# A change to a kernel

A Trainium2 kernel in raw Bass. Each change is traced through the code before it is run; then its result is given, and at the end why.

## The inputs

From the reference program:

~~~python
D_MODEL = 1024
BATCH = 1
SEQ = 512
DEPTH = 2
HEAD_DIM = 64
ROT_DIM = HEAD_DIM // 4
ROPE_THETA = 500000.0
NORM_EPS = 1e-6
Q_BLOCK = 128
D_FF = 2816
SB_HEADS = 4
NSA_HEADS = 8
NSA_GROUPS = 2
NSA_HPG = NSA_HEADS // NSA_GROUPS
NSA_CMP_LEN = 32
NSA_CMP_STRIDE = 16
NSA_CMP_HIDDEN = 2 * HEAD_DIM
NSA_SEL_LEN = 64
NSA_SEL_N = 16
NSA_WINDOW = 512
NSA_FORCED_SCORE = 1.0e4
DSA_HEADS = 4
DSA_IDX_HEADS = 8
DSA_IDX_DIM = 32
DSA_IDX_ROT = DSA_IDX_DIM // 4
DSA_TOPK = 256
SB_W = SB_HEADS * HEAD_DIM
NSA_QW = NSA_HEADS * HEAD_DIM
NSA_KVW = NSA_GROUPS * HEAD_DIM
DSA_QW = DSA_HEADS * HEAD_DIM
IN_WIDTHS = (SB_W, SB_W, SB_W,
             NSA_QW, NSA_KVW, NSA_KVW, NSA_KVW, NSA_KVW, NSA_KVW, NSA_KVW, 3 * NSA_HEADS,
             DSA_QW, HEAD_DIM, HEAD_DIM, DSA_IDX_HEADS * DSA_IDX_DIM, DSA_IDX_DIM, DSA_IDX_HEADS)
D_IN = sum(IN_WIDTHS)
DEPTH_2 = 1
HEADS_PER_GROUP = 8
DILATED_GROUPS = ((128, 1), (512, 4), (2048, 16))
N_GROUPS = len(DILATED_GROUPS)
def setup_inputs(seed=0):
    out = dict(first_inputs(seed))
    for name, value in second_inputs(seed + 1).items():
        if name != "x":
            out[name + "_2"] = value
    return out
def setup_inputs(seed=0):
    import zlib
    import numpy as np
    out = dict(_drawn_inputs(seed))
    spreads = {}
    factors = {'ffn1_norm': 2.922,
     'nsa_q_norm': 8.0,
     'nsa_k_norm': 8.0,
     'dsa_q_norm': 8.0,
     'dsa_k_norm': 8.0,
     'ffn2_norm': 4.012,
     'b_glu_2': 24.033,
     'b_conv_ln_2': 24.805,
     'rel_bias_table_2': 8.0,
     'g_pre_mix_2': 8.0,
     'b_dw_2': 31.689,
     'g_conv_ln_2': 8.0,
     'b_conv_out_2': 37.349,
     'g_post_mix_2': 8.0,
     'g_pre_ffn_2': 7.27,
     'g_post_ffn_2': 8.0}
    for name, (base, spread) in spreads.items():
        noise = np.random.default_rng([zlib.crc32(name.encode()), seed]).standard_normal(out[name].shape)
        drawn = base * np.exp(spread * noise) if base else spread * noise
        out[name] = jnp.asarray(drawn.astype(out[name].dtype))
    for name, factor in factors.items():
        out[name] = (out[name] * factor).astype(out[name].dtype)
    return out
~~~

## The kernel

This version passes the check below. Parts that the changes do not touch are left out, as marked.

~~~python
import math
import itertools
from contextlib import ExitStack
import numpy as np
import concourse.bass as bass
from concourse import mybir
P = 128
F32 = mybir.dt.float32
F32R = mybir.dt.float32r
ALU = mybir.AluOpType
ACT = mybir.ActivationFunctionType
AX = mybir.AxisListType
D, S, L = 1024, 512, 2
KD = D // P
# ... lines 15 to 20 left out
UNIT = 8 * P
SLOTS = 4
AHEAD = 3
GATE_UNITS, GATE_SLOTS = 16, 2
FFN_UNITS = 2 * FT + KD * 3
HD, G, SB_H = 64, 2, 4
STRIDE, NC = 16, 32
IDX_D = 32
# ... lines 29 to 31 left out
NG, NH2, CW = 3, 8, 31
CU = S + CW - 1
BW = 640
B2_WIDTHS = dict(b_value=KD, b_gate=KD, b_dw=KD, w_dw=KD * CW, g_ln=KD, b_ln=KD, b_conv_out=KD, g_post_mix=KD, g_post_ffn=KD)
B2 = {n: (sum(list(B2_WIDTHS.values())[:i]), w) for i, (n, w) in enumerate(B2_WIDTHS.items())}
B2_COLS = sum(B2_WIDTHS.values())
SBUF_END = 229344
class Place:
    def __init__(self, nc, start):
        self.nc, self.at, self.most = nc, start, start
    def tensor(self, name, cols, dtype=F32):
        t = self.nc.alloc_sbuf_tensor_at(name, [P, cols], dtype, offset=self.at)
        self.at += -(-cols * 4 // 32) * 32
        assert self.at <= 229368, (name, self.at)
        return t
def program(nc, A, out, layers=L, dumps=()):
    n_units = A["units"].shape[0]
    fixed = Place(nc, 16512)
# ... lines 50 to 52 left out
    h_hi = fixed.tensor("h_hi", KD * S, F32R)
    h_lo = fixed.tensor("h_lo", KD * S, F32R)
    raw = [fixed.tensor(f"unit_raw{s}", UNIT) for s in range(SLOTS)]
    w_hi, w_lo = [], []
    for i in range(SLOTS):
        if i == GATE_SLOTS:
            w_idle_at = fixed.at
        w_hi.append(fixed.tensor(f"unit_hi{i}", UNIT, F32R))
        w_lo.append(fixed.tensor(f"unit_lo{i}", UNIT, F32R))
    cst = fixed.tensor("constants", A["constants"].shape[1])
    gains = fixed.tensor("gains", A["gains"].shape[1])
# ... lines 64 to 69 stand in the diff
    ident, ones = cst[:, 0:P], cst[:, P:2 * P]
    inv_d_sq = cst[:, 2 * P:3 * P]
    inv_d = inv_d_sq[:, 0:1]
    arena = fixed.at
# ... lines 74 to 83 left out
    o_lo = part3.tensor("o_lo", KD * S, F32R)
    m_hi = part3.tensor("m_hi", KD * S, F32R)
    m_lo = part3.tensor("m_lo", KD * S, F32R)
# ... lines 87 to 119 left out
    cmp_t, gate_z = idle.tensor("cmp_t", 256), idle.tensor("gate_z", S)
# ... lines 121 to 146 left out
    b2 = nc.alloc_sbuf_tensor_at("block2_columns", [P, B2_COLS], F32, offset=SBUF_END - B2_COLS * 4)
# ... lines 148 to 152 left out
    u_conv = blk.tensor("u_conv", KD * CU)
    merge = Place(nc, blk.at)
    m_lo2 = merge.tensor("m_lo2", KD * S, F32R)
    ya = nc.alloc_sbuf_tensor_at("ya", [P, KD * S], F32, offset=merge.at)
    m_hi2 = merge.tensor("m_hi2", KD * S, F32R)
    c_hi_at = merge.at
# ... lines 159 to 165 stand in the diff
    o_hi2 = split_o.tensor("o_hi2", 4 * S, F32R)
    v2 = blk.tensor("v2", TB * NG * 512)
    qk = [blk.tensor(f"qk{i}", 6 * S) for i in range(2)]
# ... lines 169 to 173 left out
    y_mix = nc.alloc_sbuf_tensor_at("y_mix", [P, KD * S], F32, offset=c_hi_at)
    x_kept = nc.dram_tensor("x_kept", (P, KD * S), F32, kind="Internal").ap()
    gates_kept = nc.dram_tensor("gates_kept", (GATE_UNITS, P, S), F32, kind="Internal").ap()
    bias_once = nc.dram_tensor("bias_once", (NG * NH2, BW), F32, kind="Internal").ap()
    bias_dram = nc.dram_tensor("bias_rows", (NG * NH2, P * BW), F32, kind="Internal").ap()
    def bc(name, i):
        return b2[:, B2[name][0] + i:B2[name][0] + i + 1]
    def tile(t, k, n=S):
        return t[:, k * n:(k + 1) * n]
    bank = [nc.alloc_psum_tensor(f"bank{i}", [P, S], F32) for i in range(8)]
# ... lines 184 to 188 left out
    unit_hi, unit_lo, unit_used = sem("unit_hi_done"), sem("unit_lo_done"), sem("unit_used")
    arrived, released = sem("arrived"), sem("released")
    passed = sem("passed")
    gate_sent = sem("gate_sent")
    stored, x_final, x_final_pool = sem("stored"), sem("x_final"), sem("x_final_pool")
    bias_made, bias_stored = sem("bias_made"), sem("bias_stored")
    bias_in = [sem(f"bias_in{i}") for i in range(2)]
    s = {}
    for n in ("gains_in bias_tab_in bias_mm bias_out_a bias_out_v glu qk_out o_out conv job_parts mean centred c_norm c_val c_hi c_lo ya_out x_post y_norm "
              "sq_summed stat_sum stat_std stat_rs stat_diag rstd h_f32 h_hi h_lo "
              "dve_step x_val x_hi x_lo pad sb_out v_out t_out turned roped small_out hid cmp_mm cmp_keys cmp_turned mixer_in zn head_sum head_std gates vcb_zero x_sent x_back gate_z ab_scaled sig_in0 sig_in1 "
              "job_red job_sc job_exp job_tr job_pv pt_out ring_in ring_out o_part gate up sig_ab rs_out hid_n hid_tr split_hi split_lo coef cmp_scaled sb_z sb_sp sb_c sb_w sb_o sb_d sb_zm sb_abs sb_e sb_ln idx_acc "
              "cmp_exp cmp_sub merged_o o_hi o_lo o_tr sig branches part_sum m_val m_hi m_lo "
              "silu prod act_hi act_lo x_new sq zeroed ssq_add").split():
        s[n] = sem(n)
# ... lines 204 to 206 left out
    def fence(e, f):
        e.drain().then_inc(arrived, 1)
        if e is nc.gpsimd:
            e.wait_ge(arrived, 4 * f + 4)
            e.sem_inc(passed, 1)
# ... lines 212 to 214 left out
        e.sem_inc(passed, 1)
    def split_hi(act, r, u):
        act.wait_ge(raw_full[u % SLOTS], 16 * (r + u // SLOTS + 1))
        if not isinstance(r, int) or r * SLOTS + u >= SLOTS:
            act.wait_ge(unit_used, SLOTS * r + u - (SLOTS - 1) + 1)
        nc.scalar.activation(w_hi[u % SLOTS][:], raw[u % SLOTS][:], ACT.Copy).then_inc(unit_hi, 1)
    def split_lo(dve, r, u):
        dve.wait_ge(unit_hi, SLOTS * r + u + 1)
        nc.vector.tensor_tensor(w_lo[u % SLOTS][:], raw[u % SLOTS][:], w_hi[u % SLOTS][:].bitcast(F32),
                                ALU.subtract).then_inc(unit_lo, 1)
    def three(out_ap, w_h, w_l, r_h, r_l, first, last):
        nc.tensor.matmul(out_ap, w_h, r_h, start=first, stop=False)
        nc.tensor.matmul(out_ap, w_h, r_l, start=False, stop=False)
        return nc.tensor.matmul(out_ap, w_l, r_h, start=False, stop=last)
    def unit_product(pe, r, u, dst, hi, lo, k0=0, n=8, first=True, last=True, late=None, each=None):
        pe.wait_ge(unit_lo, SLOTS * r + u + 1)
        for k in range(n):
            w = slice(k * P, (k + 1) * P)
            if late is not None and k == n - 1:
                pe.wait_ge(late, n)
            if each is not None:
                pe.wait_ge(each, k + 1)
            mm = three(dst, w_hi[u % SLOTS][:, w], w_lo[u % SLOTS][:, w], tile(hi, k0 + k), tile(lo, k0 + k),
                       first and k == 0, last and k == n - 1)
        mm.then_inc(unit_used, 1)
    SPREAD_AT = 5
    def unit_part(pe, r, u, dst, first, end):
        if first == 0:
            pe.wait_ge(unit_lo, SLOTS * r + u + 1)
        for k in range(first, end):
            w = slice(k * P, (k + 1) * P)
            mm = three(dst[:], w_hi[u % SLOTS][:, w], w_lo[u % SLOTS][:, w], tile(h_hi, k), tile(h_lo, k), k == 0, k == KD - 1)
        if end == KD:
            mm.then_inc(unit_used, 1)
# ... lines 249 to 255 left out
    def sum_pe(pe):
        pe.wait_ge(consts_loaded, 16)
        for b in range(TB):
            mm = nc.tensor.matmul(bank[7][:, b:b + 1], ssq[:, b * P:(b + 1) * P], inv_d, start=True, stop=True)
        mm.then_inc(s["stat_sum"], 1)
# ... lines 261 to 275 left out
    def stats_dve(dve, use):
        dve.wait_ge(s["stat_std"], use + 1)
        nc.vector.reciprocal(tiny[:, 4:4 + TB], tiny[:, 0:TB]).then_inc(s["stat_rs"], 1)
        dve.wait_ge(s["stat_rs"], use + 1)
        for b in range(TB):
            nc.vector.tensor_scalar(diag[:, b * P:(b + 1) * P], ident, tiny[:, 4 + b:5 + b], None,
                                    ALU.mult).then_inc(s["stat_diag"], 1)
        dve.wait_ge(s["rstd"], use + 1)
    def scaled_hi(act, xk, hk, gain):
        nc.scalar.activation(hk, xk, ACT.Copy, scale=gain).then_inc(s["h_hi"], 1)
# ... lines 286 to 289 left out
    def ffn_pe(pe, f, r, post=False):
# ... lines 291 to 336 left out
    def ffn_act(act, f, r, g=None, last=False):
# ... lines 338 to 363 left out
    def ffn_dve(dve, f, r, g=None, last=False):
# ... lines 365 to 369 left out
        dve.sem_inc(s["x_new"], 2)
# ... lines 371 to 420 left out
            nc.gpsimd.tensor_tensor(ssq[:], ssq[:], sq[m % 2][:], ALU.add).then_inc(s["ssq_add"], 1)
# ... lines 422 to 424 left out
    def natural_unit(pe, r, u, banks, k0, nk, cols, first, last, read=None):
# ... lines 426 to 603 left out
    def mix1_dve(dve, f, r):
# ... lines 605 to 643 left out
        for u in range(32):
# ... lines 645 to 667 left out
            for c in range(3):
                for pair, at in enumerate((14, 15)):
# ... lines 670 to 675 left out
                    for b in blocks:
                        last = normalise(4 * c + b, zn[b], every, n, gn[:, c * 512:c * 512 + n * HD],
                                         cos16[:, b * 16:(b + 1) * 16], sin16[:, b * 16:(b + 1) * 16])
                        if c == 2:
                            link(last)
                            last = rope(zn[b][:, 128:512], every, 12, IDX_D, 4, cos8[:, b * 8:(b + 1) * 8], sin8[:, b * 8:(b + 1) * 8])
# ... lines 682 to 732 left out
        b, at = divmod(q, JOBS)
        uses = [("turn", *tile_of(q))] if tile_of(q) else []
# ... lines 735 to 757 left out
    gate_pieces, gate_end, at = {}, {0: -1}, 24 + GATE_FIRST
# ... lines 759 to 790 left out
    def mix2_pe(pe, f, r):
# ... lines 792 to 807 left out
        def turn(n, kb):
            pe.wait_ge(s["job_exp"], 4 * n + 4)
            dst = ring(("turn", n, kb))
            for c in range(4):
                mm = nc.tensor.transpose(dst[:, c * P:(c + 1) * P], prob[n % 2][:, c * S + kb * P:c * S + (kb + 1) * P], ident)
            mm.then_inc(s["ring_in"], 1)
# ... lines 814 to 840 left out
        def index(b, h):
            n, rows = (b + 1) * P, slice(32 * (h % 4), 32 * (h % 4) + 32)
            nc.tensor.matmul(ring(("index", b, h))[:, 0:n], heads_t[rows, (9 + h // 4) * S + b * P:(9 + h // 4) * S + (b + 1) * P],
                             heads_t[rows, 11 * S:11 * S + n], start=True, stop=True).then_inc(s["ring_in"], 1)
# ... lines 845 to 955 left out
            nc.scalar.activation(qk_hi_tile(t), tile(heads_t, t), ACT.Copy).then_inc(s["split_hi"], 1)
# ... lines 957 to 971 left out
                src = arrives(("turn", *tile_of(q)))
# ... lines 973 to 1099 left out
                dve.sem_inc(s["o_out"], 1)
# ... lines 1101 to 1122 left out
            nc.vector.tensor_tensor(tile(qk_lo, t), tile(heads_t, t), qk_hi_tile(t).bitcast(F32), ALU.subtract).then_inc(s["split_lo"], 1)
        dve.wait_ge(s["split_hi"], 10)
        nc.vector.tensor_tensor(kc_lo[:], kc_t[:], kc_hi[:].bitcast(F32), ALU.subtract).then_inc(s["split_lo"], 1)
# ... lines 1126 to 1181 left out
    def mix3_act(act, f, r, gn_col, l):
        def gates_in(m):
            if m == 0:
                act.wait_ge(gate_sent, 16 * GATE_UNITS * l + 16 * GATE_UNITS)
            act.dma_start(sig_ab[m % 2][:].rearrange("p (e t) -> p e t", e=2),
                          gates_kept[2 * m:2 * m + 2].rearrange("e p t -> p e t")).then_inc(s[f"sig_in{m % 2}"], 16)
# ... lines 1188 to 1208 left out
            nc.scalar.activation(tile(m_hi, m), val[0][:], ACT.Copy).then_inc(s["m_hi"], 1)
# ... lines 1210 to 1229 left out
        dve.sem_inc(s["x_new"], 2)
# ... lines 1231 to 1233 left out
            nc.vector.tensor_tensor(tile(o_lo, t), tile(o_t, t), tile(o_hi, t).bitcast(F32), ALU.subtract).then_inc(s["o_lo"], 1)
# ... lines 1235 to 1250 left out
            nc.vector.tensor_tensor(sig_c[m % 3][:], sig_c[m % 3][:], branch_bank(m, 2)[:], ALU.mult).then_inc(s["branches"], 1)
# ... lines 1252 to 1254 left out
            nc.vector.tensor_tensor(val[0][:], part[0][:], sig_c[m % 3][:], ALU.add).then_inc(s["m_val"], 1)
            dve.wait_ge(s["m_hi"], m + 1)
            nc.vector.tensor_tensor(tile(m_lo, m), val[0][:], tile(m_hi, m).bitcast(F32), ALU.subtract).then_inc(s["m_lo"], 1)
# ... lines 1258 to 1266 left out
                nc.vector.tensor_tensor(x[:, a], x[:, a], bank[3 + t % 2][:], ALU.add).then_inc(s["x_new"], 1)
# ... lines 1268 to 1272 left out
    def bias_rows_pe(pe):
        pe.wait_ge(s["bias_tab_in"], 32)
        for g in range(NG):
# ... lines 1276 to 1278 left out
            nc.tensor.matmul(bank[2 * g + 1][0:NH2, 0:P], lhs, hot[:, 512:BW], start=True, stop=True).then_inc(s["bias_mm"], 1)
    def bias_loads_act(act):
        act.dma_start(bias_tab[0:33, :], A["bias_table"]).then_inc(s["bias_tab_in"], 16)
        act.dma_start(one_hot[0:33, :], A["bias_one_hot"]).then_inc(s["bias_tab_in"], 16)
    def bias_rows_act(act):
        for g in range(NG):
            act.wait_ge(s["bias_mm"], g + 1)
            row = bias_row[0:NH2, g * BW:(g + 1) * BW]
            nc.scalar.activation(row[:, 0:512], bank[2 * g][0:NH2, :], ACT.Copy)
            nc.scalar.activation(row[:, 512:BW], bank[2 * g + 1][0:NH2, 0:P], ACT.Copy).then_inc(s["bias_out_a"], 1)
    def bias_rows_pool(pool):
        for g in range(NG):
            pool.wait_ge(s["bias_out_a"], g + 1)
            pool.dma_start(bias_once[g * NH2:(g + 1) * NH2], bias_row[0:NH2, g * BW:(g + 1) * BW]).then_inc(bias_made, 16)
    def bias_copies_pool(pool, l):
        n = NG * NH2 // L
        pool.wait_ge(bias_made, 16 * NG)
        rows = bias_once[bass.ds(n * l, n)].unsqueeze(1).to_broadcast([n, P, BW])
# ... lines 1297 to 1302 stand in the diff
    def job2(n):
        return n // 8, n // 4, n % 4
    def qk_tile(p, h, i):
        return slice(64 * (h % 2), 64 * (h % 2) + 64), qk[p % 2], i * S
    def blk1_pe(pe, f, r):
        pe.wait_ge(s["h_lo"], 2)
# ... lines 1309 to 1368 left out
        def slot(p, t):
            if 0 <= t - 2 < 8:
                pv(8 * p + t - 2)
            if t < 8:
                sc(8 * p + t)
            if 0 <= t - 1 < 8:
                tr(8 * p + t - 1)
        for p in range(PAIRS):
            for i in range(6):
                u = 28 + 6 * p + i
                pe.wait_ge(s["v_out"], 3 * TB)
                if 6 * p + i >= 2:
                    pe.wait_ge(s["qk_out"], 6 * p + i - 1)
                pe.wait_ge(unit_lo, SLOTS * r + u + 1)
                for k in range(KD):
                    w = slice(k * P, (k + 1) * P)
                    mm = three(bank[i % 2][:], w_hi[u % SLOTS][:, w], w_lo[u % SLOTS][:, w], tile(h_hi, k), tile(h_lo, k),
                               k == 0, k == KD - 1)
                    if k == 3 and p > 0:
                        slot(p - 1, 2 * i)
# ... lines 1389 to 1396 stand in the diff
        stats_act(act, 0, eps_col[:, 0:1])
        for u in range(12):
            split_hi(act, r, u + AHEAD)
            if u >= 8:
                act.wait_ge(unit_used, SLOTS * r + u + 1 + 1)
                for k in (2 * u - 16, 2 * u - 15):
                    act.wait_ge(s["h_f32"], k + 1)
                    nc.scalar.activation(tile(h_hi, k), val[k % 2][:], ACT.Copy).then_inc(s["h_hi"], 1)
            if u % 4 == 3:
                g = u // 4
                act.wait_ge(s["stat_rs"], 1)
                act.wait_ge(unit_used, SLOTS * r + u + 1 + 1)
# ... lines 1409 to 1412 left out
        for u in range(12, 28):
            c, j = divmod(u - 12, 2)
            split_hi(act, r, u + AHEAD)
            if j == 1:
                act.wait_ge(unit_used, SLOTS * r + u + 1 + 1)
# ... lines 1418 to 1420 left out
        def slot(p, t):
            if not 1 <= t <= 8:
                return
            n = 8 * p + t - 1
            b = n % 4
            (c0, c1, c2), width = spans(b)
            act.wait_ge(s["job_red"], n + 1)
            if n >= 1:
                act.wait_ge(s["job_tr"], n)
            nc.scalar.activation(prob2[:, 0:width], neg_s2[:, 0:width], ACT.Exp, scale=-1.0, bias=neg_m2[:, n:n + 1],
                                 accum_out=den2[:, n:n + 1]).then_inc(s["job_exp"], 1)
            act.wait_ge(s["job_tr"], n + 1)
            if n >= 1:
                act.wait_ge(s["job_pv"], n)
            for g, (at, w) in enumerate((c0, c1, c2)):
                a = nc.scalar.activation(prob_t2[:, at:at + w], bank[5 + g][:, 0:w], ACT.Copy)
            a.then_inc(s["pt_out"], 1)
        for p in range(PAIRS):
            for i in range(6):
                u = 28 + 6 * p + i
                split_hi(act, r, u + AHEAD)
                if p > 0:
                    slot(p - 1, 2 * i)
                act.wait_ge(unit_used, SLOTS * r + u + 1 + 1)
                if p >= 2 and i == 0:
                    act.wait_ge(s["job_pv"], 8 * (p - 1))
                nc.scalar.activation(qk[p % 2][:, i * S:(i + 1) * S], bank[i % 2][:], ACT.Copy,
# ... lines 1448 to 1455 stand in the diff
        nc.vector.tensor_copy(ssq[:], bank[6][:]).then_inc(s["rs_out"], 1)
        dve.wait_ge(s["rs_out"], 1)
        def normalised(k):
            if k >= 2:
                dve.wait_ge(s["h_lo"], k - 1)
            g = 3 * L * KD + k
            nc.vector.scalar_tensor_tensor(out=val[k % 2][:], in0=tile(x, k), scalar=gains[:, g:g + 1], in1=ssq[:],
                                           op0=ALU.mult, op1=ALU.mult).then_inc(s["h_f32"], 1)
        def normalised_lo(k):
            dve.wait_ge(s["h_hi"], k + 1)
            nc.vector.tensor_tensor(tile(h_lo, k), val[k % 2][:], tile(h_hi, k).bitcast(F32), ALU.subtract).then_inc(s["h_lo"], 1)
        taps = [(c, k) for c in range(KD) for k in range(CW)]
        at = [0]
        def convolve(count, tiles):
            while count > 0 and at[0] < len(taps) and taps[at[0]][0] < tiles:
                c, k = taps[at[0]]
                u0 = c * CU
                w = bc("w_dw", c * CW + k)
                if at[0] > 0:
                    dve.wait_ge(s["conv"], at[0])
                if k == 0:
                    dve.wait_ge(s["glu"], c + 1)
                    ins = nc.vector.tensor_scalar(val[0][:], u_conv[:, u0:u0 + S], w, bc("b_dw", c), ALU.mult, ALU.add)
                else:
                    dst = val[0][:] if k < CW - 1 else u_conv[:, u0 + CW - 1:u0 + CU]
                    ins = nc.vector.scalar_tensor_tensor(out=dst, in0=u_conv[:, u0 + k:u0 + k + S], scalar=w, in1=val[0][:],
                                                         op0=ALU.mult, op1=ALU.add)
                ins.then_inc(s["conv"], 1)
                at[0] += 1
                count -= 1
# ... lines 1486 to 1504 left out
        def slot(p, t):
            if 0 <= t - 2 < 8:
                n = 8 * p + t - 2
                _, h, b = job2(n)
                dve.wait_ge(s["job_pv"], n + 1)
                nc.vector.reciprocal(rden2[:, n:n + 1], den2[:, n:n + 1]).then_inc(s["dve_step"], 1)
                dve.wait_ge(s["dve_step"], n + 1)
                nc.vector.tensor_scalar(o2[:, b * 512 + h * HD:b * 512 + (h + 1) * HD], o_bank, rden2[:, n:n + 1], None,
                                        ALU.mult).then_inc(s["o_out"], 1)
            if t < 8:
                n = 8 * p + t
                _, h, b = job2(n)
                dve.wait_ge(s["job_sc"], n + 1)
                dve.wait_ge(bias_in[h % 2], 16 * 3 * (h // 2 + 1))
                if n >= 1:
                    dve.wait_ge(s["job_exp"], n)
                for g, (c0, w) in enumerate(spans(b)[0]):
                    off = (256, 768, 1280)[g]
                    ins = nc.vector.tensor_tensor_reduce(out=neg_s2[:, c0:c0 + w], in0=bank[2 + g][:, 0:w],
                                                         in1=bias_t[h % 2][:, off - w:off], scale=-1.0, scalar=3e38,
                                                         op0=ALU.add, op1=ALU.min, accum_out=neg_m3[:, g:g + 1])
                ins.then_inc(s["job_parts"], 1)
                dve.wait_ge(s["job_parts"], n + 1)
                nc.vector.tensor_reduce(neg_m2[:, n:n + 1], neg_m3[:, 0:3], AX.X, ALU.min).then_inc(s["job_red"], 1)
                dve.wait_ge(s["job_red"], n + 1)
        for p in range(PAIRS):
            for i in range(6):
                u = 28 + 6 * p + i
                split_lo(dve, r, u + AHEAD)
                for half in range(2):
# ... lines 1535 to 1543 stand in the diff
        pool.wait_ge(bias_stored, 16 * L)
        for h in range(NH2):
            if h >= 2:
                pool.wait_ge(s["job_red"], 4 * (h - 1))
            for g in range(NG):
                src = bias_dram[g * NH2 + h][P - 1:P - 1 + P * (BW - 1)].rearrange("(a w) -> a w", w=BW - 1)
# ... lines 1550 to 1636 stand in the diff
            if m >= 2:
                act.wait_ge(s["sq_summed"], m - 1)
            nc.scalar.activation(sq[m % 2][:], tile(y_mix, m), ACT.Square).then_inc(s["sq"], 1)
        stats_act(act, 1, eps_col[:, 0:1], bank[5])
        for k in range(KD):
            act.wait_ge(s["x_post"], k + 1)
            g = (3 * L + 1) * KD + k
            scaled_hi(act, tile(x, k), tile(h_hi, k), gains[:, g:g + 1])
            if k >= 2:
                act.wait_ge(s["sq_summed"], KD - 1 + k - 1)
# ... lines 1647 to 1654 stand in the diff
            nc.vector.tensor_tensor(tile(o_lo2, t), bank[t % 2][:], tile(o_hi2, t).bitcast(F32), ALU.subtract).then_inc(s["o_lo"], 1)
        dve.wait_ge(s["mean"], 1)
# ... lines 1657 to 1665 stand in the diff
                    dve.wait_ge(s["c_lo"], k - 1)
                nc.vector.scalar_tensor_tensor(out=val[k % 2][:], in0=u_conv[:, k * CU + CW - 1:(k + 1) * CU],
                                               scalar=bc("g_ln", k), in1=bank[6][:], op0=ALU.mult, op1=ALU.mult).then_inc(s["c_norm"], 1)
            if k >= 1:
# ... lines 1670 to 1696 stand in the diff
                if k >= 2:
                    dve.wait_ge(s["x_post"], k - 1)
                nc.vector.scalar_tensor_tensor(out=val[k % 2][:], in0=tile(y_mix, k), scalar=bc("g_post_mix", k), in1=bank[6][:],
                                               op0=ALU.mult, op1=ALU.mult).then_inc(s["y_norm"], 1)
# ... lines 1701 to 1703 left out
    def blk2_pool(pool, f):
        fence(pool, f)
        nc.gpsimd.memset(ssq[:], 0.0).then_inc(s["ssq_add"], 2)
        sum_squares(pool)
        for k in range(KD):
            pool.wait_ge(s["y_norm"], k + 1)
            nc.gpsimd.tensor_tensor(tile(x, k), tile(x, k), val[k % 2][:], ALU.add).then_inc(s["x_post"], 1)
# ... lines 1711 to 1725 left out
    PER_LAYER, PHASES = 52, 5
    R2, F2 = L * PER_LAYER, L * PHASES
    with nc.Block() as block:
        @block.sync
        def _(sp):
# ... lines 1731 to 1738 left out
            with sp.Fori(1, n_units // SLOTS) as r:
                for q in range(SLOTS):
                    sp.wait_ge(unit_lo, SLOTS * r + q - (SLOTS - 1))
# ... lines 1742 to 1750 left out
        def _(pe):
            pe.sem_inc(unit_used, 1)
            bias_rows_pe(pe)
            with pe.Fori(0, L) as l:
                r, f = l * PER_LAYER, l * PHASES
                ffn_pe(pe, f, r)
                mix1_pe(pe, f + 1, r + 17)
                mix2_pe(pe, f + 2, r + 25)
# ... lines 1759 to 1766 stand in the diff
            bias_rows_act(act)
            act.wait_ge(gains_loaded, 16)
            for m in range(KD):
                act.wait_ge(loaded[m // 2], 16)
                scaled_hi(act, tile(x, m), tile(h_hi, m), gains[:, m:m + 1])
                if m >= 3:
                    act.wait_ge(s["ssq_add"], m - 2)
                nc.scalar.activation(sq[m % 2][:] if m else ssq[:], tile(x, m), ACT.Square).then_inc(s["sq"], 1)
# ... lines 1775 to 1778 left out
            with act.Fori(0, L) as l:
                r, f = l * PER_LAYER, l * PHASES
                ffn_act(act, f, r, 3 * KD * l + KD)
                mix1_act(act, f + 1, r + 17, l)
                mix2_act(act, f + 2, r + 25, l)
# ... lines 1784 to 1791 stand in the diff
            nc.vector.memset(eps_col[:, 1:2], LN_EPS)
            dve.wait_ge(gains_loaded, 16)
            for m in range(KD):
                dve.wait_ge(loaded[m // 2], 16)
                scaled_lo(dve, tile(x, m), tile(h_hi, m), tile(h_lo, m), gains[:, m:m + 1], m + 1)
                if m == 1:
                    split_lo(dve, 0, 0)
                if m >= 1:
                    dve.wait_ge(s["sq"], m + 1)
                    if m >= 2:
                        dve.wait_ge(s["ssq_add"], m - 1)
                    nc.vector.tensor_tensor(ssq[:], ssq[:], sq[m % 2][:], ALU.add).then_inc(s["ssq_add"], 1)
# ... lines 1804 to 1806 left out
            with dve.Fori(0, L) as l:
                r, f = l * PER_LAYER, l * PHASES
                ffn_dve(dve, f, r, 3 * KD * l + KD)
                mix1_dve(dve, f + 1, r + 17)
                mix2_dve(dve, f + 2, r + 25)
# ... lines 1812 to 1819 stand in the diff
            with pool.Fori(0, L) as l:
                f = l * PHASES
                ffn_pool(pool, f)
# ... lines 1823 to 1833 left out
def whole_units(w):
    return column_tiles(w).reshape(-1, P, UNIT)
def gate_up_units(w):
    return w.reshape(KD, P, 2, FT, P).transpose(3, 2, 1, 0, 4).reshape(2 * FT, P, UNIT)
def down_units(w):
    tiles = column_tiles(w)
# ... lines 1840 to 1843 left out
def natural_units(w):
    q = w.shape[1] // 512
    return w.reshape(4, 2, P, q, 512).transpose(3, 0, 2, 1, 4).reshape(4 * q, P, UNIT)
# ... lines 1847 to 1852 left out
def mixer_units(a, l):
    w, parts, at = a["w_in"][l], {}, 0
# ... lines 1855 to 1867 left out
    branches = whole_units(np.concatenate([a["w_br_a"][l], heads_b, a["w_br_c"][l]], 0))
    merge = [gates[2, :2]]
# ... lines 1870 to 1874 left out
def block2_units(a):
    w = a["w_in_2"][0]
    aw = NG * NH2 * HD
    q, k, v = w[:, :aw], w[:, aw:2 * aw], w[:, 2 * aw:3 * aw]
    glu, ga, gc = w[:, 3 * aw:3 * aw + 2 * D], w[:, 3 * aw + 2 * D:3 * aw + 3 * D], w[:, 3 * aw + 3 * D:]
    glu = whole_units(glu).reshape(2, KD, P, UNIT).transpose(1, 0, 2, 3).reshape(2 * KD, P, UNIT)
# ... lines 1881 to 1888 stand in the diff
    w2 = a["nsa_cmp_w2"][l].transpose(1, 0, 2).reshape(P, 2 * HD)
    pos = a["nsa_cmp_pe"][l].reshape(2, 2, STRIDE, HD).transpose(3, 0, 1, 2).reshape(HD, 4 * STRIDE)
    return np.concatenate([np.broadcast_to(row, (P, len(row))), w2, np.concatenate([pos, pos])], 1)
def rope_table(pos, rot):
    inv = (np.float32(500000.0) ** (-np.arange(0, rot, 2, dtype=np.float32) / np.float32(rot))).astype(np.float32)
# ... lines 1894 to 1953 left out
~~~

## The check

Each version is built for the chip and then run in the instruction-level simulator with its race detector on. The run must end, and the outputs must be finite and agree with the reference within bounds. A version can fail by a data race, a semaphore race, a deadlock, NaN or inf, wrong values, a read of memory that it has not written, or a refusal by the build. The simulator fills memory that was never written with NaN and refuses most reads of bytes that still belong to an earlier tile. The race detector takes semaphore waits and drains, with what follows from them, as order. Queue order serves between TensorE's matmuls and transposes, except in the row-tile case below; on another engine it does not order a compute instruction's write after an earlier compute instruction's read, whatever the distance. It also counts as data races, when nothing orders them, two engines on one PSUM bank and 32-partition quadrant, reads included; two matmuls from different row tiles of one tiling mode into one bank and quadrant; and two Pool instructions in which different Q7 cores both read or both write the same 16 partitions, the cores being counted from each operand's start partition. A wait on an engine's compute instruction covers its earlier compute instructions. Most reads of SBUF or PSUM bytes last written under another tensor's name are refused, padding included.

## Change 1, to the kernel above

~~~diff
--- before.py
+++ after.py
@@ -64,6 +64,7 @@
     tiny = fixed.tensor("norm_small", 8)
     eps_col = fixed.tensor("eps_col", 2)
     val = [fixed.tensor(f"val{i}", S) for i in range(2)]
+    sq_at = fixed.at
     sq = [fixed.tensor(f"sq{i}", S) for i in range(2)]
     ssq = fixed.tensor("ssq", S)
     diag = val[0]
@@ -159,7 +160,8 @@
     c_hi = merge.tensor("c_hi", KD * S, F32R)
     c_lo = merge.tensor("c_lo", KD * S, F32R)
     o_lo2 = nc.alloc_sbuf_tensor_at("o_lo2", [P, 4 * S], F32R, offset=merge.at)
-    sig2 = [merge.tensor(f"sig2_{i}", S) for i in range(2)]
+    sig2 = [merge.tensor(f"sig2_{i}", 2 * S) for i in range(3)]
+    sig2.append(nc.alloc_sbuf_tensor_at("sig2_3", [P, 2 * S], F32, offset=sq_at))
     part2_ = [merge.tensor(f"part2_{i}", S) for i in range(2)]
     o2 = blk.tensor("o2", TB * NH2 * HD)
     split_o = Place(nc, blk.at)
@@ -1297,6 +1299,12 @@
         pool.dma_start(bias_dram[bass.ds(n * l, n)].rearrange("h (a w) -> h a w", w=BW), rows).then_inc(bias_stored, 16)
     PAIRS = NH2 // 2
     VB = ([0, 1, 2, 3], [4, 5, 6, 7], [0, 1, 2, 3])
+    GATES2, TAIL_FIRST = 8, 28 + 6 * PAIRS
+    BLK1_GROUPS, BLK2_GROUPS = 15, 7
+    TAIL_SLOTS = 10
+    SENT_BASE = 16 * GATE_UNITS * L
+    def tail_slots(e, k):
+        return [t for t in range(TAIL_SLOTS) if (2 * t + 1) * KD * GATES2 // (2 * TAIL_SLOTS) == KD * e + k]
     def spans(b):
         n0, n = min(b + 1, 2) * P, (b + 1) * P
         return ((0, n0), (n0, n), (n0 + n, n)), n0 + 2 * n
@@ -1389,8 +1397,21 @@
                 mm.then_inc(unit_used, 1)
                 if p > 0:
                     slot(p - 1, 2 * i + 1)
-        for t in range(10):
-            slot(PAIRS - 1, t)
+        for e in range(GATES2):
+            u = TAIL_FIRST + e
+            if e < 2:
+                pe.wait_ge(s["qk_out"], 6 * PAIRS - 1 + e)
+            else:
+                pe.wait_ge(s["gate_z"], e - 1)
+            pe.wait_ge(unit_lo, SLOTS * r + u + 1)
+            for k in range(KD):
+                w = slice(k * P, (k + 1) * P)
+                mm = three(bank[e % 2][:], w_hi[u % SLOTS][:, w], w_lo[u % SLOTS][:, w], tile(h_hi, k), tile(h_lo, k),
+                           k == 0, k == KD - 1)
+                if k == KD - 1:
+                    mm.then_inc(unit_used, 1)
+                for t in tail_slots(e, k):
+                    slot(PAIRS - 1, t)
     def blk1_act(act, f, r):
         fence(act, f)
         act.dma_start(b2[:], A["block2_columns"]).then_inc(s["mixer_in"], 16)
@@ -1448,8 +1469,17 @@
                                      scale=QS if i % 2 == 0 else 1.0).then_inc(s["qk_out"], 1)
                 if p > 0:
                     slot(p - 1, 2 * i + 1)
-        for t in range(10):
-            slot(PAIRS - 1, t)
+        act.wait_ge(s["glu"], KD)
+        for e in range(GATES2):
+            u = TAIL_FIRST + e
+            split_hi(act, r, u + AHEAD)
+            for k in range(KD):
+                for t in tail_slots(e, k):
+                    slot(PAIRS - 1, t)
+            act.wait_ge(unit_used, SLOTS * r + u + 1 + 1)
+            if e >= 2:
+                act.wait_ge(gate_sent, SENT_BASE + 16 * (e - 1))
+            nc.scalar.activation(sq[e % 2][:], bank[e % 2][:], ACT.Copy).then_inc(s["gate_z"], 1)
     def blk1_dve(dve, f, r):
         fence(dve, f)
         stats_dve(dve, 0)
@@ -1535,9 +1565,12 @@
                     if p > 0:
                         slot(p - 1, 2 * i + half)
                     convolve(3, KD)
-        for t in range(10):
-            slot(PAIRS - 1, t)
-            convolve(3, KD)
+        for e in range(GATES2):
+            split_lo(dve, r, TAIL_FIRST + e + AHEAD)
+            for k in range(KD):
+                for t in tail_slots(e, k):
+                    slot(PAIRS - 1, t)
+                    convolve(3, KD)
         convolve(1000, KD)
     def blk1_pool(pool, f):
         fence(pool, f)
@@ -1550,87 +1583,156 @@
                 lo = 256 if g == 0 else 0
                 off = (0, 256, 768)[g]
                 pool.dma_start(bias_t[h % 2][:, off:off + 512 - lo], src[:, lo:512]).then_inc(bias_in[h % 2], 16)
+        for e in range(GATES2):
+            pool.wait_ge(s["gate_z"], e + 1)
+            pool.dma_start(gates_kept[e], sq[e % 2][:]).then_inc(gate_sent, 16)
+            if e >= 1:
+                pool.wait_ge(gate_sent, SENT_BASE + 16 * e)
+    CONV_UNIT = (8, 9, 12, 15, 16, 17, 18, 19)
+    GATES_AT = {2: (10, 11), 3: (13, 14)}
+    GATE_BANKS = ((2, 0), (1, 3), (2, 0), (1, 3))
+    MIX_FIRST = 20
+    def conv_bank(m):
+        return bank[4 + m % 2]
+    def sig_count(m):
+        return 2 * m + 2 if m < 4 else 8 + m - 3
+    def sig_of(m):
+        return sig2[m % 2 if m not in (4, 5) else m - 2]
     def blk2_pe(pe, f, r):
+        unit_product(pe, r, 0, bank[2][:], h_hi, h_lo)
         fence(pe, f)
-        for k in range(KD):
-            mm = nc.tensor.matmul(bank[5][:], inv_d_sq, u_conv[:, k * CU + CW - 1:(k + 1) * CU], start=(k == 0), stop=(k == KD - 1))
-        mm.then_inc(s["mean"], 1)
-        for t in range(4):
+        def turn(t):
             if t >= 2:
                 pe.wait_ge(s["o_lo"], t - 1)
             for b in range(TB):
                 mm = nc.tensor.transpose(bank[t % 2][:, b * P:(b + 1) * P], o2[:, b * 512 + t * P:b * 512 + (t + 1) * P], ident)
             mm.then_inc(s["o_tr"], 1)
-        pe.wait_ge(s["o_lo"], 4)
-        for u in range(4):
+        def attention_out(u, no, banks, free):
             pe.wait_ge(unit_lo, SLOTS * r + u + 1)
             for i in range(2):
-                if 2 * u + i >= 2:
-                    pe.wait_ge(s["ya_out"], 2 * u + i - 1)
+                if free[i]:
+                    pe.wait_ge(s["ya_out"], free[i])
                 for k in range(4):
+                    if no == 0 and i == 0:
+                        pe.wait_ge(s["o_lo"], max(k, 1) + 1)
                     w = slice((4 * i + k) * P, (4 * i + k + 1) * P)
-                    mm = three(bank[i][:], w_hi[u][:, w], w_lo[u][:, w], tile(o_hi2, k), tile(o_lo2, k), k == 0, k == 3)
+                    mm = three(bank[banks[i]][:], w_hi[u % SLOTS][:, w], w_lo[u % SLOTS][:, w], tile(o_hi2, k), tile(o_lo2, k), k == 0, k == 3)
             mm.then_inc(unit_used, 1)
-            if u == 2:
-                pe.wait_ge(s["ssq_add"], 2 + KD)
-                sum_pe(pe)
+        turn(0)
+        turn(1)
+        for k in range(KD):
+            mm = nc.tensor.matmul(bank[5][:], inv_d_sq, u_conv[:, k * CU + CW - 1:(k + 1) * CU], start=(k == 0), stop=(k == KD - 1))
+        mm.then_inc(s["mean"], 1)
+        turn(2)
+        turn(3)
+        attention_out(1, 0, (0, 1), (0, 0))
+        attention_out(2, 1, (3, 4), (0, 0))
+        pe.wait_ge(s["ssq_add"], 2 + KD)
+        sum_pe(pe)
+        pe.wait_ge(s["ya_out"], 2)
+        unit_part(pe, r, 3, bank[0], 0, SPREAD_AT)
         spread_pe(pe, 0)
-        pe.wait_ge(s["ya_out"], KD)
-        with pe.Fori(0, 2) as i:
-            for t in range(4):
-                pe.wait_ge(s["m_val"], 4 * i + t + 1)
-                for j in range(3):
-                    hi, lo = (c_hi, c_lo) if j == 2 else (h_hi, h_lo)
-                    if j == 2:
-                        pe.wait_ge(s["c_lo"], KD)
-                    unit_product(pe, r + 1 + 3 * i, 3 * t + j, bank[3 * (t % 2) + j][:], hi, lo)
+        unit_part(pe, r, 3, bank[0], SPREAD_AT, KD)
+        attention_out(4, 2, (1, 3), (2, 3))
+        attention_out(5, 3, (4, 5), (4, 4))
+        pe.wait_ge(s["ya_out"], 5)
+        unit_product(pe, r, 6, bank[1][:], h_hi, h_lo)
+        pe.wait_ge(s["ya_out"], 6)
+        unit_product(pe, r, 7, bank[3][:], h_hi, h_lo)
+        for m in range(KD):
+            for j, u in enumerate(GATES_AT.get(m, ())):
+                pe.wait_ge(s["sig"], 2 * m - 4 + j + 1)
+                unit_product(pe, r, u, bank[GATE_BANKS[m][j]][:], h_hi, h_lo)
+            if m < 2:
+                pe.wait_ge(s["ya_out"], 7 + m)
+            else:
+                pe.wait_ge(s["branches"], m - 1)
+            unit_product(pe, r, CONV_UNIT[m], conv_bank(m)[:], c_hi, c_lo, each=s["c_lo"] if m == 0 else None)
         pe.wait_ge(s["m_lo"], KD - 1)
         for m in range(KD):
             pe.wait_ge(s["x_new"], m + 1)
-            unit_product(pe, r + 7 + m // 4, m % 4, bank[6 + m % 2][:], m_hi2, m_lo2, late=s["m_lo"])
+            unit_product(pe, r, MIX_FIRST + m, bank[6 + m % 2][:], m_hi2, m_lo2, late=s["m_lo"])
             if m >= 1:
                 tile_sum_pe(pe, m - 1, KD + m, bank[5], s["sq_summed"])
         tile_sum_pe(pe, KD - 1, 2 * KD, bank[5], s["stat_sum"])
         spread_pe(pe, 1)
     def blk2_act(act, f, r):
+        def gates_in(m):
+            act.dma_start(sig_of(m)[:].rearrange("p (e t) -> p e t", e=2),
+                          gates_kept[2 * m - 8:2 * m - 6].rearrange("e p t -> p e t")).then_inc(s[f"sig_in{m % 2}"], 16)
         fence(act, f)
         for t in range(4):
             act.wait_ge(s["o_tr"], t + 1)
             nc.scalar.activation(tile(o_hi2, t), bank[t % 2][:], ACT.Copy).then_inc(s["o_hi"], 1)
+        act.wait_ge(gate_sent, SENT_BASE + 16 * GATES2)
         def square(k):
             act.wait_ge(s["centred"], k + 1)
             act.wait_ge(s["ssq_add"], k + 1)
             nc.scalar.activation(sq[k % 2][:], u_conv[:, k * CU + CW - 1:(k + 1) * CU], ACT.Square).then_inc(s["sq"], 1)
-        def attention_out(u):
+        def attention_out(u, no, banks):
             act.wait_ge(unit_used, SLOTS * r + u + 1 + 1)
             for i in range(2):
-                nc.scalar.activation(tile(ya, 2 * u + i), bank[i][:], ACT.Copy).then_inc(s["ya_out"], 1)
-        split_hi(act, r, AHEAD)
-        for u, tiles in enumerate(((0, 1, 2), (3, 4, 5), (6, 7))):
-            for k in tiles:
-                square(k)
-            attention_out(u)
-            split_hi(act, r, u + 1 + AHEAD)
+                nc.scalar.activation(tile(ya, 2 * no + i), bank[banks[i]][:], ACT.Copy).then_inc(s["ya_out"], 1)
+        def sigmoids(m):
+            if m < 4:
+                act.wait_ge(unit_used, SLOTS * r + (GATES_AT[m][1] if m in GATES_AT else 7) + 1 + 1)
+                if m >= 2:
+                    act.wait_ge(s["branches"], m - 1)
+                for j in range(2):
+                    nc.scalar.activation(sig_of(m)[:, j * S:(j + 1) * S], bank[GATE_BANKS[m][j]][:], ACT.Sigmoid).then_inc(s["sig"], 1)
+            else:
+                act.wait_ge(s[f"sig_in{m % 2}"], 16 * (m // 2 - 1))
+                nc.scalar.activation(sig_of(m)[:], sig_of(m)[:], ACT.Sigmoid).then_inc(s["sig"], 1)
+        split_hi(act, r, 3)
+        for k in range(KD):
+            square(k)
+            if k == 4:
+                attention_out(1, 0, (0, 1))
+                split_hi(act, r, 4)
+        gates_in(4)
+        attention_out(2, 1, (3, 4))
+        split_hi(act, r, 5)
         stats_act(act, 0, eps_col[:, 1:2])
+        gates_in(5)
+        split_hi(act, r, 6)
         for k in range(KD):
             act.wait_ge(s["c_norm"], k + 1)
             nc.scalar.activation(val[k % 2][:], val[k % 2][:], ACT.Silu, bias=bc("b_ln", k)).then_inc(s["c_val"], 1)
             act.wait_ge(s["c_val"], k + 1)
             nc.scalar.activation(tile(c_hi, k), val[k % 2][:], ACT.Copy).then_inc(s["c_hi"], 1)
-            if k == 0:
-                attention_out(3)
-        with act.Fori(0, 2) as i:
-            for t in range(4):
-                for j in range(3):
-                    split_hi(act, r + 1 + 3 * i, 3 * t + j + AHEAD)
-                    if j < 2:
-                        act.wait_ge(unit_used, SLOTS * (r + 1 + 3 * i) + 3 * t + j + 1 + 1)
-                        act.wait_ge(s["branches"], 4 * i + t + 1)
-                        nc.scalar.activation(sig2[j][:], bank[3 * (t % 2) + j][:], ACT.Sigmoid).then_inc(s["sig"], 1)
-                act.wait_ge(s["m_val"], 4 * i + t + 3)
-                nc.scalar.activation(m_hi2[:, bass.ds(4 * i * S + t * S, S)], val[t % 2][:], ACT.Copy).then_inc(s["m_hi"], 1)
+            if k == 1:
+                split_hi(act, r, 7)
+            if k == 4:
+                attention_out(4, 2, (1, 3))
+                split_hi(act, r, 8)
+            if k == 7:
+                attention_out(5, 3, (4, 5))
+                split_hi(act, r, 9)
+                split_hi(act, r, 10)
+        act.wait_ge(unit_used, SLOTS * r + 3 + 1 + 1)
+        sigmoids(0)
+        sigmoids(1)
+        for u in range(8, MIX_FIRST):
+            split_hi(act, r, u + AHEAD)
+            m = CONV_UNIT.index(u) if u in CONV_UNIT else None
+            if m in GATES_AT:
+                sigmoids(m)
+            if u == 10:
+                sigmoids(4)
+                sigmoids(5)
+            if u == 13:
+                gates_in(6)
+            if u == 14:
+                sigmoids(6)
+            if u == 16:
+                gates_in(7)
+            if u == 17:
+                sigmoids(7)
+            if m is not None:
+                act.wait_ge(s["m_val"], m + 1)
+                nc.scalar.activation(tile(m_hi2, m), val[m % 2][:], ACT.Copy).then_inc(s["m_hi"], 1)
         for m in range(KD):
-            split_hi(act, r + 7 + m // 4, m % 4 + AHEAD)
+            split_hi(act, r, MIX_FIRST + m + AHEAD)
             act.wait_ge(s["x_new"], m + 3)
             if m == 0:
                 act.wait_ge(s["ssq_add"], KD + 2)
@@ -1647,8 +1749,6 @@
             nc.scalar.activation(sq[k % 2][:], tile(x, k), ACT.Square).then_inc(s["sq"], 1)
     def blk2_dve(dve, f, r):
         fence(dve, f)
-        dve.sem_inc(s["m_val"], 2)
-        dve.sem_inc(s["branches"], 1)
         dve.sem_inc(s["x_new"], 2)
         for t in range(4):
             dve.wait_ge(s["o_hi"], t + 1)
@@ -1657,9 +1757,10 @@
         for k in range(KD):
             uk = u_conv[:, k * CU + CW - 1:(k + 1) * CU]
             nc.vector.tensor_tensor(uk, uk, bank[5][:], ALU.subtract).then_inc(s["centred"], 1)
-        for u in range(AHEAD):
-            split_lo(dve, r, u + AHEAD)
-        stats_dve(dve, 0)
+        for u in range(3, 7):
+            split_lo(dve, r, u)
+            if u == 5:
+                stats_dve(dve, 0)
         for k in range(KD + 1):
             if k < KD:
                 if k >= 2:
@@ -1670,27 +1771,28 @@
                 dve.wait_ge(s["c_hi"], k)
                 nc.vector.tensor_tensor(tile(c_lo, k - 1), val[(k - 1) % 2][:], tile(c_hi, k - 1).bitcast(F32),
                                         ALU.subtract).then_inc(s["c_lo"], 1)
-            if k == 0:
-                split_lo(dve, r, 2 * AHEAD)
-        with dve.Fori(0, 2) as i:
-            for t in range(4):
-                for j in range(3):
-                    split_lo(dve, r + 1 + 3 * i, 3 * t + j + AHEAD)
-                dve.wait_ge(unit_used, SLOTS * (r + 1 + 3 * i) + 3 * t + 3 + 1)
-                dve.wait_ge(s["sig"], 8 * i + 2 * t + 2)
-                a = bass.ds(4 * i * S + t * S, S)
-                nc.vector.tensor_tensor(part2_[0][:], sig2[0][:], ya[:, a], ALU.mult)
-                nc.vector.scalar_tensor_tensor(out=part2_[1][:], in0=bank[3 * (t % 2) + 2][:], scalar=b2[:, bass.ds(B2["b_conv_out"][0] + 4 * i + t, 1)],
-                                               in1=sig2[1][:], op0=ALU.add, op1=ALU.mult).then_inc(s["branches"], 1)
-                dve.wait_ge(s["branches"], 4 * i + t + 2)
-                nc.vector.tensor_tensor(val[t % 2][:], part2_[0][:], part2_[1][:], ALU.add).then_inc(s["m_val"], 1)
-                dve.wait_ge(s["m_hi"], 4 * i + t + 1)
-                nc.vector.tensor_tensor(m_lo2[:, a], val[t % 2][:], m_hi2[:, a].bitcast(F32), ALU.subtract).then_inc(s["m_lo"], 1)
-        with dve.Fori(0, 2) as i:
-            for t in range(4):
-                split_lo(dve, r + 7 + i, t + AHEAD)
-                dve.wait_ge(unit_used, SLOTS * (r + 7 + i) + t + 1 + 1)
-                nc.vector.tensor_copy(y_mix[:, bass.ds(4 * i * S + t * S, S)], bank[6 + t % 2][:]).then_inc(s["x_new"], 1)
+            if k in (3, 6):
+                split_lo(dve, r, 7 + k // 6)
+        split_lo(dve, r, 9)
+        split_lo(dve, r, 10)
+        for u in range(8, MIX_FIRST):
+            split_lo(dve, r, u + AHEAD)
+            if u not in CONV_UNIT:
+                continue
+            m = CONV_UNIT.index(u)
+            dve.wait_ge(unit_used, SLOTS * r + u + 1 + 1)
+            dve.wait_ge(s["sig"], sig_count(m))
+            nc.vector.tensor_tensor(part2_[0][:], sig_of(m)[:, 0:S], tile(ya, m), ALU.mult)
+            nc.vector.scalar_tensor_tensor(out=part2_[1][:], in0=conv_bank(m)[:], scalar=bc("b_conv_out", m),
+                                           in1=sig_of(m)[:, S:2 * S], op0=ALU.add, op1=ALU.mult).then_inc(s["branches"], 1)
+            dve.wait_ge(s["branches"], m + 1)
+            nc.vector.tensor_tensor(val[m % 2][:], part2_[0][:], part2_[1][:], ALU.add).then_inc(s["m_val"], 1)
+            dve.wait_ge(s["m_hi"], m + 1)
+            nc.vector.tensor_tensor(tile(m_lo2, m), val[m % 2][:], tile(m_hi2, m).bitcast(F32), ALU.subtract).then_inc(s["m_lo"], 1)
+        for m in range(KD):
+            split_lo(dve, r, MIX_FIRST + m + AHEAD)
+            dve.wait_ge(unit_used, SLOTS * r + MIX_FIRST + m + 1 + 1)
+            nc.vector.tensor_copy(tile(y_mix, m), bank[6 + m % 2][:]).then_inc(s["x_new"], 1)
         stats_dve(dve, 1)
         for k in range(KD + 1):
             if k < KD:
@@ -1759,8 +1861,8 @@
                 mix3_pe(pe, f + 3, r + 29)
                 ffn_pe(pe, f + 4, r + 35)
             blk1_pe(pe, F2, R2)
-            blk2_pe(pe, F2 + 1, R2 + 13)
-            ffn_pe(pe, F2 + 2, R2 + 22, post=True)
+            blk2_pe(pe, F2 + 1, R2 + BLK1_GROUPS)
+            ffn_pe(pe, F2 + 2, R2 + BLK1_GROUPS + BLK2_GROUPS, post=True)
         @block.scalar
         def _(act):
             bias_loads_act(act)
@@ -1784,8 +1886,8 @@
                 mix3_act(act, f + 3, r + 29, 3 * KD * l + 2 * KD, l)
                 ffn_act(act, f + 4, r + 35, 3 * KD * l + 3 * KD)
             blk1_act(act, F2, R2)
-            blk2_act(act, F2 + 1, R2 + 13)
-            ffn_act(act, F2 + 2, R2 + 22, last=True)
+            blk2_act(act, F2 + 1, R2 + BLK1_GROUPS)
+            ffn_act(act, F2 + 2, R2 + BLK1_GROUPS + BLK2_GROUPS, last=True)
         @block.vector
         def _(dve):
             nc.vector.memset(eps_col[:, 0:1], EPS)
@@ -1812,8 +1914,8 @@
                 mix3_dve(dve, f + 3, r + 29, 3 * KD * l + 2 * KD)
                 ffn_dve(dve, f + 4, r + 35, 3 * KD * l + 3 * KD)
             blk1_dve(dve, F2, R2)
-            blk2_dve(dve, F2 + 1, R2 + 13)
-            ffn_dve(dve, F2 + 2, R2 + 22, last=True)
+            blk2_dve(dve, F2 + 1, R2 + BLK1_GROUPS)
+            ffn_dve(dve, F2 + 2, R2 + BLK1_GROUPS + BLK2_GROUPS, last=True)
         @block.gpsimd
         def _(pool):
             bias_rows_pool(pool)
@@ -1881,8 +1983,11 @@
     qk = np.stack([whole_units(q).reshape(NG, NH2 // 2, P, UNIT), whole_units(k).reshape(NG, NH2 // 2, P, UNIT)], 1)
     qk = qk.transpose(2, 0, 1, 3, 4).reshape(-1, P, UNIT)
     ao = column_tiles(a["w_attn_out_2"][0]).reshape(4, 2, P, 4, P).transpose(0, 2, 1, 3, 4).reshape(4, P, UNIT)
-    merge = np.stack([whole_units(ga), whole_units(gc), whole_units(a["w_conv_out_2"][0])], 1).reshape(-1, P, UNIT)
-    return [natural_units(v), glu, qk, ao, merge, whole_units(a["w_mix_out_2"][0])]
+    ga, gc, conv = whole_units(ga), whole_units(gc), whole_units(a["w_conv_out_2"][0])
+    tail = np.stack([ga[4:], gc[4:]], 1).reshape(-1, P, UNIT)
+    merge = np.stack([ga[0], ao[0], ao[1], gc[0], ao[2], ao[3], ga[1], gc[1], conv[0], conv[1], ga[2], gc[2], conv[2], ga[3], gc[3],
+                      *conv[3:]])
+    return [natural_units(v), glu, qk, tail, merge, whole_units(a["w_mix_out_2"][0])]
 def mixer_gains(a, l):
     q, k, dq, dk = a["nsa_q_norm"][l], a["nsa_k_norm"][l], a["dsa_q_norm"][l], a["dsa_k_norm"][l]
     row = np.concatenate([q] * 8 + [k[1]] * 2 + [k[2]] * 2 + [dq] * 4 + [dk] * 2 + [k[0]] * 2)
~~~

### Trace

1. The diff, in order.
 - `sq_at` marks the address of `sq`. `sig2` becomes three tensors of 2S columns, plus `sig2_3` laid over `sq0`/`sq1`.
 - New constants: 8 tail gates, 15 and 7 groups, `SENT_BASE`, `tail_slots`.
 - The blk1 tails on PE, ACT and DVE interleave 8 gate units (banks 0 and 1) with slots 0..9. ACT copies each gate to `sq`, and Pool stores it to `gates_kept` with `gate_sent`.
 - blk2 on PE, ACT and DVE is rewritten: a new unit order, gates 4..7 reloaded by DMA, `sig`, `branches` and `m_val` recounted, two `sem_inc`s dropped.
 - The callers and the host packing follow.

2. Unit counts. `TAIL_FIRST` is 28+24 = 52, so the tail is 52..59, which is 15 groups. The blk2 list is ga0, ao0, ao1, gc0, ao2, ao3, ga1, gc1, conv0, conv1, ga2, gc2, conv2, ga3, gc3, conv3..7: 20 units, plus 8 mix units = 28 = 7 groups. 15+7 = 22 = 13+9, so the FFN start does not move. Tail `split_lo` reaches 59+3 = 62, which is blk2 unit 2, and blk2 starts at 3. `CONV_UNIT` and `GATES_AT` match the packing. This closes.

3. Tail slots. `(2t+1)*64//20` gives 3, 9, 16, 22, 28, 35, 41, 48, 54, 60, so each t occurs once and the last is e=7, k=4. Can it deadlock? PE at e=2 waits `gate_z` 1; ACT at e=0 has only slot 0, which is empty for ACT, then waits for unit 52 and copies. At e=1 ACT's slot 1 needs `job_red` 25 (DVE slot 0) and `job_tr` 25 (PE slot 1, in unit 53); PE has no later need of ACT there but `job_exp`, issued first. No cycle is visible. Banks 0 and 1 are guarded by `qk_out` 23, 24 and then `gate_z`.

4. `sq` as a two-slot ring in blk1. Pool runs `pool.dma_start(gates_kept[e], sq[e % 2][:]).then_inc(gate_sent, 16)`, then `if e >= 1: pool.wait_ge(gate_sent, SENT_BASE + 16 * e)`.
 - e=0: DMA 0 is issued, with no wait.
 - e=1: DMA 1 is issued after `gate_z` 2, and only then does Pool wait for SENT_BASE+16.
 - ACT at e=2 waits `SENT_BASE + 16 * (e - 1)`, also +16, before overwriting `sq[0]`.

 Is +16 necessarily DMA 0? Nothing makes DMA 1 wait for DMA 0: `gate_z` 2 comes from ACT's second copy, which for e<2 has no `gate_sent` wait. Both are in flight on one semaphore. The Trainium skill's DMA page says that the participating engines finish independently, and that two in-flight DMAs sharing a semaphore can satisfy a wait for the first with the second's increments. So +16 may be 8 from each. At e=4, DMAs 2 and 3 may both be open when ACT waits +48: Pool before issuing 3 has only waited +32. The pattern repeats to e=7. The printed counting elsewhere avoids this: `raw_full` is per slot, `sig_in0`/`sig_in1` and `bias_in` are by parity. The wait is therefore ambiguous, and as a consequence the write of `sq[0]` is not ordered after DMA 0's read.

5. The drain of this ring. ACT in blk2 waits `SENT_BASE + 16 * GATES2`, the full total, before `square` reuses `sq`; that is unambiguous. The reads of `gates_kept` follow the same wait. This part closes.

6. PE's unit 0 before the blk2 fence writes bank 2. The last DVE reads of bank 2 are job 31's scores. ACT's job-31 slot waits `job_red` 32 before the exponential that produces its later `pt_out`. The body of `pv` is left out, so its wait on `pt_out` is not printed; bank 2 is left there.

7. blk2 memory. `o_lo2` takes 8192 bytes at the start of `sig2_0`; `sig2_0` and `sig2_1` are 4096 each, so they cover it exactly, and `sigmoids(0)` comes after `attention_out(5, ...)` has waited for unit 5. `sig2_2` lies beyond it. `gates_in(5)` writes `sig2_3` over `sq` after `stats_act`, and PE's `sum_pe` waited `ssq_add` 2+KD, so Pool has finished reading `sq`. Names: `sig2_3` is written by the DMA before its sigmoid reads it. The space total cannot be formed from the printed lines; growth is 8 KiB.

8. `sig` counting in blk2. `sig_count(m)` gives 2, 4, 6, 8, 9, 10, 11, 12, assuming order 0..7. ACT's actual order: `sigmoids(0)` and `sigmoids(1)` bring `sig` to 4. At u=10, `sigmoids(4)` and `sigmoids(5)` bring it to 6. Only at u=12 does `sigmoids(2)` run (7, 8). At u=14 `sigmoids(6)` gives 9, at u=15 `sigmoids(3)` gives 10, 11, and at u=17 `sigmoids(7)` gives 12.
 - DVE at m=2 waits 6, which is reached before `sigmoids(2)`. Does something else order it? `unit_used` of unit 12 comes from PE, which waits `sig` 1, 2 and `branches` 1 only. `split_lo(15)` needs ACT's `split_hi(15)`, issued before `sigmoids(2)`. `m_hi` 2 is from u=9.
 - So DVE's read of `sig2[0]` is not ordered with ACT's write of it.
 - At m=3 the wait of 8 also precedes `sigmoids(3)`. This is a genuine data race in blk2.

9. The remaining waits. `gates_kept[2*m-8:2*m-6]` for m=4 is ga4, gc4, as packed in `tail`. The blk2 waits on `sig_in` and the blk1 waits on `gate_z` start from zero, which needs the fence to clear the `s` semaphores; those lines are left out, but unbased waits such as `job_exp` inside the layer loop imply it. PE's `branches` waits m-1 protect banks 4 and 5 at m≥2; m=0, 1 use `ya_out` 7, 8.

10. Ranking. Two faults stand: the shared `gate_sent` count with two DMAs in flight in the blk1 tail, and the premature `sig` counts in blk2. The first is met earlier in the run, already at e=1, and lies in the program's structure on every schedule. The forecast is a semaphore race on `gate_sent`; should the detector accept same-queue DMA counts, the data race on `sig2` would follow.

Verdict before the run: it fails with a semaphore race (chance of passing: 4 in 100).

### Result

The version failed with a semaphore race.

~~~text
SemaphoreRace: Pool (I-15694) waits for semaphore $116 gate_sent >= 528, which can be met by Pool (I-15690) (incremented it to 528) and also by Pool (I-15692) (incremented it to 544): on hardware the wait may pass after either.
~~~

## Trying a fix

Step 4 found this: 528 is SENT_BASE 512 plus 16, waited for by Pool at `e` = 1, with the two named increments from DMAs 0 and 1. Waiting before each issue suffices and keeps the semaphore. Step 8's premature `sig` counts are mended in `sig_count`.

~~~diff
--- before.py
+++ after.py
@@ -1586,7 +1586,7 @@
         for e in range(GATES2):
             pool.wait_ge(s["gate_z"], e + 1)
-            pool.dma_start(gates_kept[e], sq[e % 2][:]).then_inc(gate_sent, 16)
             if e >= 1:
                 pool.wait_ge(gate_sent, SENT_BASE + 16 * e)
+            pool.dma_start(gates_kept[e], sq[e % 2][:]).then_inc(gate_sent, 16)
     CONV_UNIT = (8, 9, 12, 15, 16, 17, 18, 19)
     GATES_AT = {2: (10, 11), 3: (13, 14)}
@@ -1596,5 +1596,5 @@
         return bank[4 + m % 2]
     def sig_count(m):
-        return 2 * m + 2 if m < 4 else 8 + m - 3
+        return (2, 4, 8, 11, 5, 6, 9, 12)[m]
     def sig_of(m):
         return sig2[m % 2 if m not in (4, 5) else m - 2]
~~~

Each gate store now starts after the previous one's full count, so ACT's wait for SENT_BASE + 16(e-1) can only mean stores 0 to e-2. The `sig` table follows ACT's order 0, 1, 4, 5, 2, 6, 3, 7; DVE's waits for 8 and 11 need only units PE reaches first, so no cycle appears. No space changes. The remaining risk is a further fault in the rewritten blk2, or in left-out lines, that the first stop hid. Chance of passing: 77 in 100.

The patched version failed with a data race.

~~~text
PsumBankConflict: PSUM bank conflict (core 0): Activation READ(bank0) and the earlier PE WRITE(bank0) both use PSUM bank 0, partitions 0-31, and nothing orders them: the earlier instruction is PE instruction #14151 and engine Activation is only synchronized with PE instructions through #14143. Two engines may not access one 2048-byte PSUM bank within the same 32-partition quadrant at the same time, reads included and whether or not their bytes overlap (here partitions 0-127 on PE and 0-127 on Activation): the bank is one single-ported RAM per partition and the hardware does not arbitrate. On trn2 the NEFF runs to completion and NRT reports TRAINIUM_NC_ERROR_TYPE_PSUM_COLLISION (NRT_EXEC_COMPLETED_WITH_ERR, code 1004), a colliding read can return corrupted data and a colliding Activation or DVE write is mostly dropped; measured for every pairing of a PE write, an Activation read or write and a DVE read or write in one block, clean across quadrants and across banks. Order the two with a semaphore wait, or put them on different banks. (neuron-cc's scheduler fences such pairs, in a pass 
~~~

### A second try, on top of the first

The `gate_sent` race is gone, and a fault that it hid now shows. The instruction numbers name no lines, but one printed place fits. `turn(2)` writes bank 0 for ACT's `o_hi2` copy and DVE's `o_lo2` subtraction at t = 2, which ends with `o_lo` 3. `turn(3)` waits for `o_lo` 2. Then `attention_out(1, 0, (0, 1), (0, 0))` writes bank 0, and its `max(k, 1) + 1` asks only for 2 at k = 0 and 1. PE can thus overwrite bank 0 while ACT, ordered only through `turn(2)`, reads it. The old loop waited for all four; the change set this off. The repair must wait for `o_lo` 3 before the first write. Bank 1 is written after k = 3 has waited for 4.

~~~diff
--- before.py
+++ after.py
@@ -1615,5 +1615,5 @@
                 for k in range(4):
                     if no == 0 and i == 0:
-                        pe.wait_ge(s["o_lo"], max(k, 1) + 1)
+                        pe.wait_ge(s["o_lo"], max(k, 2) + 1)
                     w = slice((4 * i + k) * P, (4 * i + k + 1) * P)
                     mm = three(bank[banks[i]][:], w_hi[u % SLOTS][:, w], w_lo[u % SLOTS][:, w], tile(o_hi2, k), tile(o_lo2, k), k == 0, k == 3)
~~~

`o_lo` 3 follows both reads of bank 0 at t = 2, so the first product of unit 1 is ordered after them. DVE reaches 3 without anything PE does later, so no deadlock arises. Later bank reuse in blk2 recounts correctly: `ya_out` 2 to 8, `sig` 1 to 4 and `branches` each cover the last read. The left-out lines and space overlaps remain the risk. Chance of passing: 83 in 100.

The patched version passed the check.

The pass confirms both ordering repairs and, with them, the `sig` table, which no run tested alone; the patched version was not run on a chip. It cures the faults. Given up are two gate stores in flight together and the overlap of unit 1's first two products with the reads at t = 2; a semaphore per `sq` slot, or another bank, would keep these. "need only units" is false: `sigmoids(2)` and `sigmoids(3)` also wait for `branches`.

## Why change 1 failed

A threshold on a shared semaphore identifies a store only if the increments of every later store that the wait does not count are ordered after the wait or after the counted increments. Before the change, blk1's tail stored no gates.

Within one 32-partition quadrant, a PSUM bank may be rewritten only after its last read there by another engine. The old wait for all four `o_lo` counts protected that.

A run on a chip could go wrong: the Trainium skill's DMA page says that engines finish independently and that two DMAs sharing a semaphore can fill a wait for the first, observed on trn2 in one test program. ACT could then overwrite `sq[0]` while it is still being read, corrupting a kept gate (not run).

The trace in hindsight. Step 4 decided the first run. Step 10's "Two faults stand" is one short: step 7 checked the memory of blk2, but no step followed bank 0 from `turn(2)` into the product of unit 1, where the second run stopped.

Step 8's fault follows from the printed lines, though no run stopped on it. Its mend went in with the first try, so neither patched run had the old counts. The patched version waits for `sig` 8 at m=2 and 11 at m=3.

Step 6 left bank 2 to the unprinted `pv`, and step 9 inferred the fence's clearing. The patched version's pass reports no conflict on bank 2 and agrees with the inference, without showing the left-out lines.

To carry over. When DMAs share one semaphore and something waits for an intermediate count, check that every increment the wait does not count is ordered after the wait or after the counted increments, as when each DMA is issued only after the previous one's full count is waited for; otherwise the threshold does not identify which DMA finished. When a wait for all reads is split into smaller counts, check that the first write to each PSUM bank still waits for that bank's last read in the same quadrant.
